# A change to a kernel

A Trainium2 kernel in Tile. Each change is traced through the code before it is run; then its result is given, and at the end why.

## The inputs

From the reference program:

~~~python
D_MODEL = 1024
BATCH = 1
SEQ = 256
DEPTH = 2
GRID_W = 64
CTX_LEN = 256
D_MIX = 1024
HEAD_DIM = 64
EPS = 1e-6
A_GROUPS = 4
A_WIDTH = A_GROUPS * HEAD_DIM
CHUNK = 128
B_HEADS = 8
B_KV_HEADS = 2
B_GROUP = B_HEADS // B_KV_HEADS
B_WIDTH = B_HEADS * HEAD_DIM
B_KV_WIDTH = B_KV_HEADS * HEAD_DIM
Q_BLOCK = 128
ATTN_SCALE = HEAD_DIM ** -0.5
ROPE_THETA = 10000.0
HALF_ROT = HEAD_DIM // 2
ROPE_FREQS = HALF_ROT // 2
C_HEADS = 4
C_WIDTH = C_HEADS * HEAD_DIM
M_CHUNK = 128
F_BIAS_LO = 3.0
F_BIAS_HI = 6.0
SPLIT_SIZES = (A_WIDTH, A_WIDTH, A_WIDTH,
               B_WIDTH, B_KV_WIDTH, B_KV_WIDTH, B_WIDTH,
               C_WIDTH, C_WIDTH, C_WIDTH, C_WIDTH, C_WIDTH, 4 * C_HEADS)
D_IN = 3 * A_WIDTH + 2 * B_WIDTH + 2 * B_KV_WIDTH + 5 * C_WIDTH + 4 * C_HEADS
N_MIXERS = 2
N_A_LAYERS = (DEPTH + 1) // 2
N_B_LAYERS = DEPTH // 2
ATTN_SCALE_2 = HEAD_DIM ** -0.5
A_DILATED = ((128, 1), (512, 4), (2048, 16))
A_N_GROUPS = 3
B_HEADS_2 = D_MODEL // HEAD_DIM
def setup_inputs(seed=0):
    out = dict(first_inputs(seed))
    for name, value in second_inputs(seed + 1).items():
        if name != "x":
            out[name + "_2"] = value
    return out
def setup_inputs(seed=0):
    import zlib
    import numpy as np
    out = dict(_drawn_inputs(seed))
    spreads = {}
    factors = {'b_ada': 4.506,
     'g_norm': 5.502,
     'b_s': 8.0,
     'g_q': 8.0,
     'g_k': 8.0,
     'g_head': 8.0,
     'norm_mix_2': 8.0,
     'norm_ffn_2': 4.813,
     'rel_bias_2': 4.696,
     'a_q_norm_2': 8.0,
     'a_k_norm_2': 8.0,
     'b_f_bias_2': 8.0,
     'b_q_norm_2': 8.0,
     'b_k_norm_2': 8.0,
     'router_group_b_2': 7.751,
     'router_expert_b_2': 8.0}
    for name, (base, spread) in spreads.items():
        noise = np.random.default_rng([zlib.crc32(name.encode()), seed]).standard_normal(out[name].shape)
        drawn = base * np.exp(spread * noise) if base else spread * noise
        out[name] = __import__('jax').numpy.asarray(drawn.astype(out[name].dtype))
    for name, factor in factors.items():
        out[name] = (out[name] * factor).astype(out[name].dtype)
    return out
~~~

## The kernel

This version passes the check below. Parts that the changes do not touch are left out, as marked.

~~~python
import math
from collections import deque
from contextlib import ExitStack
import numpy as np
import concourse.bass as bass
import concourse.tile as tile
from concourse import mybir
F32 = mybir.dt.float32
F16 = mybir.dt.float16
BF16 = mybir.dt.bfloat16
I32 = mybir.dt.int32
AF = mybir.ActivationFunctionType
OP = mybir.AluOpType
# ... lines 14 to 16 left out
WS = 256.0
# ... lines 18 to 105 left out
    at = [(g * 3 + k) * D + hf * 512 for hf in range(2) for g in range(3) for k in range(3)]
    w["a_w_in"] = np.stack([blocks(wa[:, c:c + 512]) for c in at])
    at = [k * D + hf * 512 for hf in range(2) for k in range(3)]
# ... lines 109 to 149 left out
    o, at = {}, 0
# ... lines 151 to 154 left out
class Stage:
    nw2, nw1, nh1, nk4, nraw = 6, 5, 6, 4, 4
    def __init__(self, ctx, tc, ap, coff, poff, loff):
# ... lines 158 to 160 left out
        self.rp = ctx.enter_context(tc.tile_pool(name="raw", bufs=1))
        self.wp = ctx.enter_context(tc.tile_pool(name="wts", bufs=1))
        self.dp = ctx.enter_context(tc.tile_pool(name="dr", bufs=1, space=bass.MemoryType.DRAM))
        self.wk = ctx.enter_context(tc.tile_pool(name="wk", bufs=1))
        self.sm = ctx.enter_context(tc.tile_pool(name="sm", bufs=1))
        self.mp = ctx.enter_context(tc.tile_pool(name="main", bufs=1))
        self.psb = {"mm": 2, "tr": 2, "s": 2, "o": 1, "ad": 1}
        self.pp = ctx.enter_context(tc.tile_pool(name="ps", bufs=1, space=PSUM))
# ... lines 169 to 176 left out
    def ps(self, tag, dt=F32):
        return self.pp.tile([128, 512], dt, name="ps_" + tag, tag=tag, bufs=self.psb[tag])
    def raw(self):
        return self.rp.tile([128, 4, 512], F32, name="raw", tag="raw", bufs=self.nraw)
    def big(self, dt=F32, shape=(8, 256)):
        return self.mp.tile([128, *shape], dt, name="big", tag="big", bufs=2)
    def qk(self, dt=F16, shape=(4, 4, 256)):
        return self.mp.tile([128, *shape], dt, name="qk", tag="qk", bufs=2)
# ... lines 185 to 192 left out
    def w2(self, n, shape=(512,)):
        return self._w(n, "w2", 512, shape, F32, self.nw2)
    def w1(self, n, shape=(256,)):
        return self._w(n, "w1", 256, shape, F32, self.nw1)
# ... lines 197 to 199 left out
        return self.wk.tile([128, D], F32, name=n, tag="k4", bufs=self.nk4)
    def k4h(self, n):
        return self.wk.tile([128, 2, D], F16, name=n, tag="k4", bufs=self.nk4)
# ... lines 203 to 208 left out
    def small(self, n, w, bufs=2):
# ... lines 210 to 220 left out
    def act(self, out, in_, func, **kw):
        return self.nc.scalar.activation(out, in_, func, **kw)
# ... lines 223 to 228 left out
    def stt(self, out, a, s, b, op0, op1):
        return self.nc.vector.scalar_tensor_tensor(out, a, s, b, op0=op0, op1=op1)
# ... lines 231 to 237 left out
        p = self.ps("mm").rearrange("p (a n) -> p a n", a=4)
# ... lines 239 to 257 left out
    def hilo(self, hi, lo, src, scale=1.0):
        self.act(hi, src, AF.Copy, scale=scale)
        if isinstance(scale, float) and scale == 1.0:
            self.tt(lo, src, hi, OP.subtract)
        else:
            self.stt(lo, src, scale, hi, OP.mult, OP.subtract)
# ... lines 264 to 267 left out
    def lane(self, name, gens, depth=2):
        if name not in self.lanes:
            self.lanes[name] = (deque(), deque(), depth)
            self.turn.append(name)
# ... lines 272 to 278 left out
    def step(self, force=False):
        for _ in range(len(self.turn)):
# ... lines 281 to 283 left out
            while len(act) < depth and wait:
                act.append(wait.popleft())
            if act and (force or act[0][1] <= self.clock):
                e = act.popleft()
                if self.advance(e):
                    act.append(e)
# ... lines 290 to 311 left out
    def after(self, g):
        self.posts.append([g, self.clock])
    def settle(self, force=False):
        old, self.posts = self.posts, []
        keep = []
        for e in old:
            if not (force or e[1] <= self.clock) or self.advance(e):
                keep.append(e)
# ... lines 320 to 327 left out
    def setup(self):
# ... lines 329 to 338 left out
        cs = self.w1("cs")[:, :24].rearrange("p (c k) -> p c k", c=3)
        o, _ = self.poff["c1"]
        src = self.params[:, o:o + 24].rearrange("p (c k) -> p c k", c=3)
        self.act(cs, src, AF.Tanh, scale=0.5)
        self.stt(cs, cs, 1.0, src, OP.add, OP.mult)
# ... lines 344 to 356 left out
    def wtile(self, tag, shape=(4, 512), dt=F16):
        return self.wp.tile([128, *shape], dt, name=tag, tag=tag, bufs=4)
    def fetch(self, src, halves=range(2)):
        raws = []
        for hf in halves:
# ... lines 362 to 364 left out
            raws.append(raw.rearrange("p (k n) -> p k n", k=4))
        return raws
    def split_w(self, wh, wl, raw, on=None):
        self.act(wh, raw, AF.Copy, scale=WS)
        (on or self.nc.vector).scalar_tensor_tensor(wl, raw, WS, wh, op0=OP.mult, op1=OP.subtract)
    def conv_steps(self, raws, halves, n=2):
        for raw in raws:
            wh, wl = self.wtile("wh"), self.wtile("wl")
            halves.append((wh, wl))
            N = raw.shape[2]
            for k in range(0, 4, n):
                self.split_w(wh[:, k:k + n, :N], wl[:, k:k + n, :N], raw[:, k:k + n])
                yield
    def conv(self, raws, n=2):
        halves = []
        for _ in self.conv_steps(raws, halves, n):
            pass
        return halves
    def load_w(self, src):
        halves, raws = [], self.fetch(src)
        self.convq.append((halves, self.conv_steps(raws, halves)))
        return halves
    def need(self, w):
        while any(h is w for h, _ in self.convq):
# ... lines 389 to 395 left out
    def proj_k(self, o, x, T, w, n0, n1, k, start, stop):
        xh, xl = x
        t = slice(T * 128, T * 128 + 128)
        wh, wl = w[k // 4]
        self.mm(o, xh[:, k, t], wh[:, k % 4, n0:n1], start, False)
        self.mm(o, xh[:, k, t], wl[:, k % 4, n0:n1], False, False)
        self.mm(o, xl[:, k, t], wh[:, k % 4, n0:n1], False, stop)
    def proj(self, x, T, w, n0, n1, post, n=0, a=0, ks=range(8)):
        self.need(w)
        p = self.ps("mm")
# ... lines 406 to 437 left out
    def ada_feat(self, blk, l, v0, gname, res):
        w = self.ap["w_ada" if blk == 0 else "w_ada_2"][l]
        def done(p):
            sb = self.w2("adasb")
            self.act(sb, p, AF.Copy)
# ... lines 443 to 448 left out
            for r in range(2) if blk == 0 else (2,):
# ... lines 450 to 452 left out
                self.stt(a, m[:, 1], 1.0, self.P(f"{gname}_{l}"), OP.add, OP.mult)
                res.append((a, m[:, 0]))
        return self.ada(blk, [(w[:, v0 * D:(v0 + 2) * D], 4)], None, done)
    def ada_quarters(self, gname, res):
        w, z, n = self.ap["w_ada_0"], self.cz, D // 4
        for r in range(2):
            m = self.cp.tile([128, 2, 8], F32, name=f"mod000{r}")
            a = self.cp.tile([128, 8], F32, name=f"modA000{r}")
            res.append((a, m[:, 0], m[:, 1]))
        for h in range(4):
# ... lines 463 to 473 left out
            sb = self.w1("adasb")
            self.act(sb[:64], p[:64, :n], AF.Copy)
# ... lines 476 to 481 left out
            for r, (a, sh, sc) in reversed(list(enumerate(res))):
                self.tt(sc[:, c], qv[:, 1, :, r], bias[:, 1, c], OP.add)
                self.stt(a[:, c], sc[:, c], 1.0, self.P(f"{gname}_0")[:, c], OP.add, OP.mult)
                self.tt(sh[:, c], qv[:, 0, :, r], bias[:, 0, c], OP.add)
            yield
    def mod_pair(self, xs, T, mods, xT, h):
# ... lines 488 to 493 left out
        v = self.w2("nv")
        for k in range(2):
            kk, c = 2 * h + k, slice(256 * k, 256 * k + 256)
            if k:
                self.ts(v[:, c], p[:, c], A[:, kk:kk + 1], OP.mult, B[:, kk:kk + 1], OP.add)
            else:
                self.act(v[:, c], p[:, c], AF.Identity, scale=A[:, kk:kk + 1], bias=B[:, kk:kk + 1])
        vv = v.rearrange("p (k w) -> p k w", k=2)
        xh, xl = (t[:, 2 * h:2 * h + 2, T * 128:T * 128 + 256] for t in xT)
        self.act(xh, vv, AF.Copy)
        self.tt(xl, vv, xh, OP.subtract)
    def ada_gate(self, blk, parts, scales, res):
        nc = self.nc
        wn, bn = ("w_ada", "b_ada") if blk == 0 else ("w_ada_2", "b_ada_2")
        segs = [(self.ap[wn][l][:, v * D:(v + 1) * D], 2) for l, v in parts]
        def bias():
            brow = self.w2("brow")
            for i, (l, v) in enumerate(parts):
                for j in range(2):
                    q = 32 * (2 * i + j)
                    nc.sync.dma_start(brow[q:q + 1, :], self.ap[bn][l:l + 1, v * D + j * 512:v * D + j * 512 + 512])
            return brow
        def done(p):
            sb = self.w2("adasb")
            for i, (l, v) in enumerate(parts):
                self.act(sb[64 * i:64 * i + 64], p[64 * i:64 * i + 64], AF.Copy, scale=scales[i])
            for i, (l, v) in enumerate(parts):
                for r in range(2 if blk == 0 and l == 0 else 1):
                    scr = self.dp.tile([1, D], F32, name=f"gs{blk}{l}{v}{r}")
                    for j in range(2):
                        q = 32 * (2 * i + j) + r + 2 * blk
                        nc.sync.dma_start(scr[:, j * 512:(j + 1) * 512], sb[q:q + 1, :])
                    res[l, v, r] = scr
        return self.ada(blk, segs, bias, done)
    def gate_bc(self, scr, n, g=None):
        if g is None:
            g = self.w2("gate")
        self.nc.gpsimd.dma_start(g, bass.AP(tensor=scr.tensor, offset=scr.offset + n * 512, ap=[[0, 128], [1, 512]]))
        return g
    def rstd_row(self, x, out):
        sq = self._w("sq", "w2", D, (D,), BF16, self.nw2)
        ss = self.small("ss", 1, 4)
        self.act(sq, x, AF.Square, scale=1.0 / 32, accum_out=ss)
        self.rpow(out, ss, EPS)
    def square(self, T, n, x):
        if n == 0:
            self.ssq[T] = self.small("ssq", 2, 4)
        sq = self._w("sqh", "w1", 512, (512,), BF16, self.nw1)
        self.act(sq, x, AF.Square, scale=1.0 / 32, accum_out=self.ssq[T][:, n:n + 1])
    def rstd2(self, T, r=None):
        ss = self.ssq[T]
        if r is None:
            r = self.small("rs", 1, 4)
        s = self.small("ss", 1, 4)
        self.stt(s, ss[:, 0:1], EPS, ss[:, 1:2], OP.add, OP.add)
        self.rpow(r, s, None)
        return r
    def normed(self, T, x):
        r = self.rstd2(T)
        y = self.k4("xn")
        a = self.ts(y[:, 0:512], x[:, 0:512], r, OP.mult)
        b = self.act(y[:, 512:1024], x[:, 512:1024], AF.Copy, scale=r)
        self.tail = (a.ins, b.ins)
        return y
    def xhat(self, x, inplace=False):
        r = self.small("rs", 1, 4)
        self.rstd_row(x, r)
        y = x if inplace else self.k4("xn")
        self.ts(y, x, r, OP.mult)
        return y
    def mod_T(self, xn, mods, xT, T):
        A, B = mods
        c = slice(T * 128, T * 128 + 128)
        for k0 in (0, 4):
            p = self.ps("tr")
            half = xn[:, k0 * 128:k0 * 128 + 512]
            half = half.rearrange("p (k n) -> p k n" if isinstance(xT, tuple) else "p (n k) -> p k n", k=4)
            for k in range(4):
                self.tr(p[:, k * 128:(k + 1) * 128], half[:, k])
            if isinstance(xT, tuple):
                v = self.w2("nv")
                out = [v[:, k * 128:(k + 1) * 128] for k in range(4)]
            else:
                out = [xT[:, k0 + k, c] for k in range(4)]
# ... lines 578 to 584 stand in the diff
            if isinstance(xT, tuple):
                xh, xl = xT
                vv = v.rearrange("p (k w) -> p k w", k=4)
                self.nc.vector.tensor_copy(xh[:, k0:k0 + 4, c], vv)
                self.nc.gpsimd.tensor_tensor(xl[:, k0:k0 + 4, c], vv, xh[:, k0:k0 + 4, c], op=OP.subtract)
    def head_rstd(self, p, H, eps_scale, sq=None):
        if sq is None:
            sq = self.w2("hsq", (H, 64)) if H > 4 else self.w1("hsq", (H, 64))
        ss = self.small("hss", H, 3)
        self.act(sq.rearrange("p h d -> p (h d)"), p, AF.Square, scale=0.125)
        self.nc.vector.tensor_reduce(ss, sq, axis=AX.X, op=OP.add)
        r = self.small("hr", H, 3)
        self.rpow(r, ss, EPS * eps_scale)
        return r
    def head_scale(self, out, x, r, H):
        self.late_pool = self.nc.gpsimd.tensor_tensor(out, x, r, op=OP.mult).ins
    def resid(self, dst, p, gt, on=None):
        t = self.w2("rsd")
        self.tt(t, p, gt, OP.mult)
        (on or self.nc.vector).tensor_tensor(dst, dst, t, op=OP.add)
    def y_T(self, y, T, k0):
        n = y.shape[1] // 128
        q = self.ps("tr")
        for k in range(n):
            self.tr(q[:, k * 128:(k + 1) * 128], y[:, k * 128:(k + 1) * 128])
        c = slice(T * 128, T * 128 + 128)
        qq = q[:, :n * 128].rearrange("p (k t) -> p k t", k=n)
        self.hilo(self.yT[0][:, k0:k0 + n, c], self.yT[1][:, k0:k0 + n, c], qq, 1.0 / 16)
    def silu(self, out, p):
        self.act(out, p, AF.Tanh, scale=0.5 / WS)
        self.stt(out, out, 1.0, p, OP.add, OP.mult)
    def logsig(self, a, z, w, s):
        nc = self.nc
        self.act(z, a, AF.Abs)
        self.act(z, z, AF.Exp, scale=-1.0)
        self.ts(w, z, 2.0, OP.add)
        nc.vector.reciprocal(w, w)
        self.tt(z, z, w, OP.mult)
        self.tt(w, z, z, OP.mult)
        self.ts(s, w, 1.0 / 17, OP.mult, 1.0 / 15, OP.add)
        for k in (13, 11, 9, 7, 5, 3, 1):
            self.tt(s, s, w, OP.mult)
            self.ts(s, s, 1.0 / k, OP.add)
        self.tt(s, s, z, OP.mult)
        self.ts(a, a, 0.0, OP.min)
        self.stt(a, s, -2.0, a, OP.mult, OP.add)
class Block1(Stage):
    def layer_w(self, l):
        return [self.ap[f"w_{n}_{l}"] for n in SEQ] + [self.ap[f"w_out_{l}"][n] for n in range(2)]
    def layer(self, l, xT, W, order, load_x, gates, follow, last, first=None):
        nc, sm, lp = self.nc, self.sm, self.mp
        ap = self.ap
        full = range(2) if l else range(4)
        K = self.layer_w(l)
        W = dict(enumerate(W))
        def load(i):
            W[i] = self.load_w(K[i])
        k8_ = self.x4(F32, (4, 256))
        ck, cq = self.x4(F16, (2, 2, 512)), self.x4(F16, (2, 2, 512))
        kv = self.x4(F16, (4, 512))
        sz_, gc_ = self.x4(F32, (4, 256)), self.x4(F32, (4, 256))
        qTs = [self.x4(F16, (4, 512)) for _ in range(2)]
        m16 = self.qk(F16, (4096,))
        m32 = self.qk(F32, (2048,))
        cgs = lp.tile([128, 4, 2, 64], F32, name="cgs", tag="cgs")
        tabs = {}
        def tables():
            for m, nm in enumerate("qk"):
                cg, sg = cgs[:, 2 * m], cgs[:, 2 * m + 1]
                self.tt(cg, self.C("cos" + nm).rearrange("p (t d) -> p t d", t=2),
                        self.P(f"g{nm}r_{l}")[:, None, :].to_broadcast([128, 2, 64]), OP.mult)
                self.tt(sg, self.C("sin" + nm).rearrange("p (t d) -> p t d", t=2),
                        self.P(f"g{nm}s_{l}")[:, None, :].to_broadcast([128, 2, 64]), OP.mult)
                tabs[nm] = (cg, sg)
        gqc = lp.tile([128, 1], F32, name="gqc8", tag="gqc8")
        self.ts(gqc, self.P(f"gqc_{l}"), 0.125, OP.mult)
        def rope(x, H, T, nm, o, t2):
            cg, sg = tabs[nm]
            self.tt(o, x, cg[:, T][:, None, :].to_broadcast([128, H, 64]), OP.mult)
            xv = x.rearrange("p h (c e f) -> p h c e f", c=2, e=2)
# ... lines 665 to 676 left out
        self.yT = tuple(yTs)
        done = set()
        KPOS = [256, 384, 0, 128]
        def post_kv(p, T):
            self.stt(G[:, T, :], p[:, 256:272], 1.0 / WS, self.P(f"bg_{l}"), OP.mult, OP.add)
            kn = self.w1("kn", (2, 64))
            r = self.head_rstd(p[:, 0:128], 2, WS * WS, kn)
            self.hilo(vh[:, T, :], vl[:, T, :], p[:, 128:256], 1.0 / WS)
            pv = p[:, 0:128].rearrange("p (h d) -> p h d", d=64)
            rb = r[:, :, None].to_broadcast([128, 2, 64])
            if T < 2:
                rope(pv, 2, T, "k", kn, self.w1("rt", (2, 64)))
# ... lines 689 to 711 left out
        def post_ckv(p, T):
            self.act(k8[T], p[:, :256], AF.Copy, scale=0.125 / WS)
            self.hilo(cvh[:, T, :, 0:64], cvl[:, T, :, 0:64],
                      p[:, 256:512].rearrange("p (h d) -> p h d", d=64), 1.0 / WS)
# ... lines 716 to 718 left out
        def post_cq(p, T):
            qs = self.w1("cqs")
            self.act(qs, p[:, :256], AF.Copy, scale=1.0 / WS)
            self.act(gc[T], p[:, 256:512], AF.Tanh, scale=0.5 / WS)
            yield 2.5
            to_T(qs, cqTh, cqTl, T)
        def post_z(p, T):
            t = self.w1("szc")
            self.silu(t, p[:, 0:256])
            self.silu(sz[T], p[:, 256:512])
            self.stt(gc[T], gc[T], 1.0, t, OP.add, OP.mult)
# ... lines 730 to 736 left out
        def post_q(p, T):
            o = self.w2("qo", (8, 64))
            r = self.head_rstd(p, 8, WS * WS, o)
            qs = self.w2("qs")
            self.act(qs, p, AF.Copy)
            v = "p (a j) d -> p a j d"
            x = qs.rearrange("p (h d) -> p h d", d=64)
            if T < 2:
                t2 = self.w2("rt", (8, 64))
# ... lines 746 to 759 left out
        def post_bz(p, T):
            t = self.w2("szb")
            self.silu(t, p)
            yb = ybs[T]
            self.stt(yb, yb, 0.5 / WS, t, OP.mult, OP.mult)
# ... lines 765 to 772 left out
        for i, nm in enumerate(SEQ):
            if nm == "gmlp":
                wsr = self.w2("wsr")
# ... lines 776 to 778 left out
                self.hilo(ws2[0], ws2[1], wsr, WS)
# ... lines 780 to 782 left out
            for n, T in enumerate(order if nm in ("kv", "ckv") or i == 0 and first else full):
# ... lines 784 to 795 left out
                self.proj(xT, T, W[i], 0, 272 if nm == "kv" else 512, lambda p, T=T: posts[nm](p, T), stages[nm], 1)
# ... lines 797 to 804 left out
        for r in g:
            t = self.x4(F32, (2, 512))
            pre.append([self.gate_bc(r, n, t[:, n]) for n in range(2)])
# ... lines 808 to 815 left out
        raws, nxt = [], []
        for T in full:
            self.until(lambda: (T, 0) in done and (T, 1) in done and (T, 2) in done)
            with self.tc.issue_after(self.late_pool):
                res[T] = load_x(T)
            for n in range(2):
                tail = (T, n) >= (full[-2], 1)
                if (T, n) == (full[-2], 1):
                    raws = self.fetch(last[0])
                self.proj(self.yT, T, W[7 + n], 0, 512, lambda p, T=T, n=n: post_o(p, T, n), 8, 0 if tail else 1)
                if T == full[-1]:
                    nxt.append(self.conv(raws))
                    if n == 0:
                        raws = self.fetch(last[1])
        return nxt
    def attention(self, T, q, kTh, kTl, vh, vl, ybs):
# ... lines 832 to 836 left out
        def pair(j):
# ... lines 838 to 843 left out
            for a in range(2):
                mx = self.small("mx", 1, 4)
                nc.vector.tensor_reduce(mx, s[a][:, :nk], axis=AX.X, op=OP.max, negate=True)
                e = self.w2("e")
                self.act(e[:, :nk], s[a][:, :nk], AF.Exp, bias=mx, scale=1.0, accum_out=den[:, 4 * a + j:4 * a + j + 1])
                es.append(e)
            yield 2.8
            eT = []
            for a in range(2):
# ... lines 853 to 858 left out
                eT.append((eh, el))
# ... lines 860 to 880 left out
    def gmlp(self, l, T, p, wsh, wsl, sz, done):
        nc = self.nc
        u = self.w2("gu")
        t = self.w2("gt")
        self.act(u, p, AF.Copy, scale=1.0 / WS)
        self.act(t, p, AF.Square, scale=1.0 / WS)
        self.ts(t, t, 0.044715, OP.mult, 1.0, OP.add)
        self.tt(t, t, u, OP.mult)
        self.act(t, t, AF.Tanh, scale=math.sqrt(2.0 / math.pi))
        self.stt(u, t, 1.0, u, OP.add, OP.mult)
# ... lines 891 to 894 left out
        xc = self.w1("xc", (4, 64))
        self.tt(xc, v, mu[:, :, None].to_broadcast([128, 4, 64]), OP.subtract)
        r = self.head_rstd(xc.rearrange("p g d -> p (g d)"), 4, 4.0)
        uz = self.w1("uz")
        self.stt(uz, u[:, :256], 0.25 / WS, sz, OP.mult, OP.mult)
        yield 5.0
        vn = self.w1("vn", (4, 64))
# ... lines 902 to 904 left out
        self.act(vnh, vn, AF.Copy)
        self.tt(vnl, vn, vnh, OP.subtract)
# ... lines 907 to 911 left out
        ya = self.w1("ya")
        self.stt(ya.rearrange("p (g d) -> p g d", d=64), s[:, :256].rearrange("p (g d) -> p g d", d=64),
                 1.0 / WS, self.P(f"bs_{l}")[:, :, None].to_broadcast([128, 4, 64]), OP.mult, OP.add)
# ... lines 915 to 918 left out
    def mlstm(self, l, G, k8, kTh, kTl, qTh, qTl, cvh, cvl, gc, full, done, m16, m32):
# ... lines 920 to 929 left out
        def stab():
# ... lines 931 to 938 left out
            for i2 in range(2):
# ... lines 940 to 950 left out
                for i in (2 * i2, 2 * i2 + 1):
                    o = 256 * (i % 2)
                    X.append(self.w2("X")[0:64].rearrange("p (n t) -> p n t", n=4))
                    M.append(self._w("M", "h1", 256, (2, 128), F32, self.nh1)[0:64])
# ... lines 955 to 958 left out
            for i in range(4):
# ... lines 960 to 974 left out
                self.act(Xi[:, 0], Mi[:, 0], AF.Exp, scale=-1.0, bias=mprev)
                self.act(Xi[:, 1], mt, AF.Exp, scale=-1.0)
# ... lines 977 to 998 left out
        def state(i):
            Xc = saved[i][1]
            kws = []
            for d in range(2):
                T = (FO[i], BO[i])[d]
                kw = self.w1("kw", (4, 64))
# ... lines 1005 to 1008 left out
                self.act(kwh, kw, AF.Copy)
                self.tt(kwl, kw, kwh, OP.subtract)
                kws.append((T, kwh, kwl))
# ... lines 1012 to 1032 left out
            self.tt(nl, CTn, nh, OP.subtract)
# ... lines 1034 to 1036 left out
        def out(T, d):
# ... lines 1038 to 1041 left out
            if d == 0:
# ... lines 1043 to 1049 left out
                for a in range(2):
                    self.act(sv[:, a], ps[a][:, :256].rearrange("p (j t) -> p j t", j=2), AF.Copy)
# ... lines 1052 to 1058 left out
            P = self.w2("P")
# ... lines 1060 to 1067 left out
            num = self.w2("num", (4, 65))
# ... lines 1069 to 1089 left out
            self.stt(dn, num[:, :, 64], -1.0, num[:, :, 64], OP.mult, OP.max)
# ... lines 1091 to 1093 left out
            if d == 0:
                cur["h"] = self.w1("hs", (4, 64))
                self.tt(cur["h"], num[:, :, 0:64], dnb, OP.mult)
                return
            h2 = self.w1("h2", (4, 64))
# ... lines 1099 to 1101 left out
            yc = self.w1("yc")
            self.stt(yc, h2.rearrange("p h d -> p (h d)"), 0.25 / WS, gc[T], OP.mult, OP.mult)
# ... lines 1104 to 1110 left out
    def run(self):
# ... lines 1112 to 1127 left out
        xs, K0, xT = {}, self.layer_w(0), [xtiles()]
        ada = self.ada_quarters("gn", m0)
        next(ada)
        W = [self.conv(self.fetch(K0[0], [0]))]
        xs[2] = self.xhat(loader(rows)(2, nc.sync), inplace=True)
        next(ada)
        for T in (3, 0, 1):
            xs[T] = self.xhat(loader(rows)(T, nc.sync), inplace=True)
        p0 = {T: self.ps(t) for T, t in ((2, "mm"), (3, "mm"), (0, "s"), (1, "s"))}
        for h in range(4):
            for T in (2, 0):
                self.mod_pair(xs, T, m0[T // 2], xT[0], h)
                if T:
                    next(ada, None)
                for t in (T, T + 1):
                    for k in (2 * h, 2 * h + 1):
                        self.proj_k(p0[t][:, :272], xT[0], t, W[0], 0, 272, k, k == 0, k == 7)
                if T:
                    next(ada, None)
                if h == 0 and T:
                    raws = self.fetch(K0[0], [1])
            if h == 0:
                W[0] += self.conv(raws)
            if h == 2:
                W.append(self.load_w(K0[1]))
                self.setup_rest()
        b1 = 16.0 / WS
        self.adaq.append(self.ada_gate(0, [(0, 2), (1, 2)], [b1, b1], st["g"]))
        self.adaq.append(self.ada_feat(0, 1, 0, "gn", st["m1"]))
        self.adaq.append(self.ada_feat(1, 0, 0, "nm", st["m", 0]))
        def gates0():
            while len(st["m1"]) < 2:
                self.tick(0, 1)
            xT.append(xtiles())
            return st["g"][0, 2, 0], st["g"][0, 2, 1]
        def follow0(T, x):
# ... lines 1164 to 1167 left out
            self.mod_T(xn, st["m1"][T // 2], xT[1], T)
            self.done.add(("x", T))
        W = self.layer(0, xT[0], W, (2, 3, 0, 1), loader(rows), gates0, follow0, self.layer_w(1)[:2], p0)
        self.adaq.append(self.ada_gate(1, [(0, 2), (0, 5)], [b1, 1.0], st["g", 0]))
        self.adaq.append(self.ada_feat(1, 0, 3, "nf", st["f", 0]))
        gf = []
        def gates1():
# ... lines 1175 to 1178 left out
            for n in range(2):
                gf.append(t[:, n])
# ... lines 1181 to 1183 left out
            self.xT = (x2[:, 0], x2[:, 1])
            return (st["g"][1, 2, 0],)
        def follow1(T, x):
            r = self.rstd2(T)
            for n in range(2):
                c = slice(n * 512, n * 512 + 512)
                self.stt(x[:, c], x[:, c], r, gf[n], OP.mult, OP.mult)
# ... lines 1191 to 1194 left out
            self.mod_T(xn, st["m", 0][0], self.xT, T)
            self.done.add(("x", T))
        self.W01 = self.layer(1, xT[1], W, (0, 1, 2, 3), loader(xd), gates1, follow1,
                              [self.ap["a_w_in"][n] for n in range(2)])
class Block2(Block1):
    def run2(self):
# ... lines 1201 to 1222 left out
        b1 = 16.0 / WS
        for i in range(2):
            if i == 0:
                self.adaq.append(self.ada_feat(1, 1, 0, "nm", st["m", 1]))
                self.adaq.append(self.ada_gate(1, [(1, 2), (1, 5)], [b1, 1.0], st["g", 1]))
# ... lines 1228 to 1246 left out
    def mixer(self, i):
        st = self.st
        if i:
            x2 = self.x2()
            self.xT = (x2[:, 0], x2[:, 1])
            self.done = set()
        xT = self.xT
        mods = st["m", i][0]
        def norm(T):
            with self.tc.issue_after(self.ada_last):
                self.mod_T(self.xn[T], mods, xT, T)
            self.done.add(("x", T))
            yield
        if i == 0:
            wo = self.dilated(xT)
        else:
            wo = self.fox(xT, norm)
# ... lines 1264 to 1306 left out
    def qk2(self, xT, w, gain, hi, lo, n):
        def post(p, T):
            r = self.head_rstd(p, 8, WS * WS)
            qn = self.w2("qn2")
            self.act(qn, p, AF.Copy)
# ... lines 1312 to 1319 left out
        def tile_(T):
            self.proj(xT, T, w, 0, 512, lambda p: post(p, T), n, 1)
# ... lines 1322 to 1327 left out
        for T in range(2):
# ... lines 1329 to 1331 left out
    def v2(self, xT, w, n):
        t = self.x4(F16, (2, 2, 512))
        hi, lo = t[:, 0], t[:, 1]
        def post(p, T):
            self.hilo(hi[:, T], lo[:, T], p, 1.0 / WS)
            yield
        for T in range(2):
            self.proj(xT, T, w, 0, 512, lambda p, T=T: post(p, T), n, 1)
        return hi, lo
    def attn2(self, q, k, v, bias, nm, den, U, tail, extra=None):
# ... lines 1342 to 1344 left out
        def pair(j):
# ... lines 1346 to 1356 left out
            for p, h in zip(s, hs):
                e = self.w2("e2")
                bt = bias(h)
                for T, (c0, c1) in enumerate(spans):
                    nc.vector.tensor_tensor_reduce(e[:, c0:c1], p[:, c0:c1], bt[:, 256 - (c1 - c0):256], op0=OP.add,
                                                   op1=OP.min, scale=-1.0, scalar=1e38, accum_out=nm[:, T, h:h + 1])
                for T, (c0, c1) in enumerate(spans):
                    self.act(e[:, c0:c1], e[:, c0:c1], AF.Exp, scale=-1.0, bias=nm[:, T, h:h + 1],
                             accum_out=den[:, T, h:h + 1])
                es.append(e)
            yield 2.5
            eT = []
            for a in range(2):
# ... lines 1370 to 1375 left out
                eT.append((eh, el))
                yield (1.0, 1.8)[a]
            for a, h in enumerate(hs):
# ... lines 1379 to 1388 left out
                if hh == 3:
                    self.act(U[:, :, b4 * 4:b4 * 4 + 4, :], ov, AF.Copy)
                if not a:
                    yield 0.3
                elif j == 3:
                    yield from tail()
        return [pair(j) for j in range(4)]
    def dilated(self, xT):
# ... lines 1397 to 1406 left out
        def merge(hf, g, Us):
# ... lines 1408 to 1414 left out
            w0, w1 = sm16("w0"), sm16("w1")
            self.tt(w0, mm, NM[:, 0, :, hs], OP.subtract)
            self.tt(w1, mm, NM[:, g, :, hs], OP.subtract)
            self.act(w0, w0, AF.Exp)
            self.act(w1, w1, AF.Exp)
# ... lines 1420 to 1422 left out
            self.tt(t, w1, DN[:, g, :, hs], OP.mult)
# ... lines 1424 to 1426 left out
            else:
                nc.vector.reciprocal(Z, Z)
                self.tt(w0, w0, Z, OP.mult)
                self.tt(w1, w1, Z, OP.mult)
            for T in range(2):
                on = nc.vector if g == 2 and T == 0 else nc.gpsimd
                on.tensor_tensor(Us[0][:, T], Us[0][:, T], w0[:, T, :, None].to_broadcast([128, 8, 64]), op=OP.mult)
                self.tt(Us[g][:, T], Us[g][:, T], w1[:, T, :, None].to_broadcast([128, 8, 64]), OP.mult)
# ... lines 1435 to 1452 left out
        for hf in range(2):
            Us = []
            for g in range(3):
# ... lines 1456 to 1458 left out
                q, qt = self.qk2(xT, W.pop(n), self.g8["a"], qk[:, 0], qk[:, 1], 4)
                k, kt = self.qk2(xT, W.pop(n + 1), self.P("ak"), qk[:, 2], qk[:, 3], 4)
# ... lines 1461 to 1473 left out
                v = self.v2(xT, W.pop(n + 2), 5)
# ... lines 1475 to 1477 left out
                Us.append(u)
# ... lines 1479 to 1481 left out
    def fox(self, xT, norm):
# ... lines 1483 to 1489 left out
        W[0] = self.W0
        wr = self.w1("wfr", (8, 16))
        nc.sync.dma_start(wr.rearrange("p k n -> p (k n)"), self.ap["b_w_f"])
        with self.tc.issue_after(self.tail[0]), self.tc.issue_after(self.tail[1]):
# ... lines 1494 to 1496 left out
        def ft(T):
            def post(p):
                self.stt(lf[:, T], p, 1.0 / WS, self.L("bf"), OP.mult, OP.add)
                yield
            self.proj(xT, T, wf, 0, 16, post)
        NC = self.mp.tile([128, 256], BF16, name="nc3", tag="nc3")
        s3 = self.mp.tile([128, 16], BF16, name="s3", tag="s3")
        def forget():
            tz = self.w1("lz", (3, 32))
            tz = [tz[:, a] for a in range(3)]
            self.logsig(lf.rearrange("p t h -> p (t h)"), *tz)
            l3 = self.w1("l3", (6, 32)).rearrange("p (t a) h -> p t a h", t=2)
# ... lines 1509 to 1517 left out
            cs = self.w1("cs2")
            lv = self._w("lv", "w1", 512, (256,), BF16, self.nw1)
            nc.vector.memset(NC, 0.0)
            self.ts(cs[:96], c[:96, :256], -1.0, OP.mult)
            for a in range(3):
# ... lines 1523 to 1525 left out
                if a < 2:
                    self.tt(cs[:96], cs[:96], lv[:96], OP.subtract)
# ... lines 1528 to 1542 left out
        for hf in range(2):
            qk = self.qk()
            q, qt = self.qk2(xT, W.pop(n), self.g8["b"], qk[:, 0], qk[:, 1], 4)
            k, kt = self.qk2(xT, W.pop(n + 1), self.P("bk"), qk[:, 2], qk[:, 3], 4)
# ... lines 1547 to 1558 left out
            v = self.v2(xT, W.pop(n + 2), 5)
# ... lines 1560 to 1566 left out
    def x_T(self, T, n):
# ... lines 1568 to 1571 left out
        self.act(self.fT[:, 4 * n:4 * n + 4, T * 128:T * 128 + 128], p.rearrange("p (k t) -> p k t", k=4), AF.Copy)
# ... lines 1573 to 1583 left out
    def router(self, T, r):
# ... lines 1585 to 1593 left out
        lt = self.w1("lt")[:, :128]
# ... lines 1595 to 1598 left out
        self.stt(lg, p[:, :20], r, self.rb, OP.mult, OP.add)
        v = lg.rearrange("p (g e) -> p g e", g=5)
        df, rk = self.w1("df")[:, :80].rearrange("p (g a b) -> p g a b", g=5, a=4), tl("rk", 5, 4)
        after = self.L("tie")[:, None].to_broadcast([128, 5, 16])
        self.tt(df, v[:, :, None, :].to_broadcast([128, 5, 4, 4]), v[:, :, :, None].to_broadcast([128, 5, 4, 4]),
                OP.subtract)
# ... lines 1605 to 1612 left out
        self.stt(sel.rearrange("p (g e) -> p g e", g=4), rk[:, 1:5], 1.5, gb, OP.is_lt, OP.mult)
        self.rt[T] = (lg, rk, gb, sel)
    def gates(self, T, out):
# ... lines 1616 to 1624 left out
        for a in range(2):
            self.stt(ts_, rk[:, 1:5], float(a), gb, OP.is_equal, OP.mult)
# ... lines 1627 to 1629 left out
        self.tt(d, v[:, 1:2], v[:, 0:1], OP.subtract)
        self.act(d, d, AF.Exp)
        self.stt(w, d, 1.0, gs, OP.add, OP.mult)
# ... lines 1633 to 1635 left out
        self.stt(g, rk[:, 1:5], 0.0, g, OP.is_equal, OP.add)
        self.stt(g, g, w, gb, OP.mult, OP.mult)
    def split_x(self, T, r):
        hi, lo = self.nhl[T] = [self._w("nhl", "w2", 1024, (1024,), F16, self.nw2) for _ in range(2)]
        x = self.x[T]
        self.act(hi, x, AF.Copy, scale=r)
        if T == 0:
            self.split_lo(T, r)
    def split_lo(self, T, r):
        hi, lo = self.nhl[T]
        self.stt(lo, self.x[T], r, hi, OP.mult, OP.subtract)
# ... lines 1647 to 1654 left out
    def onehot(self, c, T, half=None):
# ... lines 1656 to 1671 left out
    def moe_gu(self, i, P, part=range(8)):
# ... lines 1673 to 1682 left out
    def moe_dn(self, i, P):
        ws = self.W2["dn", P] = []
        for a in range(2):
            t = (self.qk(F32, (8, 256)) if P % 2 else self.big()).rearrange("p (f n) d -> p f (n d)", f=2)
            self.nc.sync.dma_start(t, self.ap["w_down"][i, 2 * P + a].rearrange("(p f) n -> p f n", p=128))
            ws.append(t)
    def moe(self, i):
        nc, tc = self.nc, self.tc
        ap, st = self.ap, self.st
        CAP = 64
# ... lines 1693 to 1696 left out
        with tc.issue_after(self.last_mm):
            self.gather0(0)
            self.warm(5)
        with tc.issue_after(self.last_mm):
            self.place(1)
        oh = self.onehot(0, 1, 0)
        with tc.issue_after(oh.ins):
            self.split_lo(1, self.rx[:, 1:2])
        self.gather0(1)
        def modulate(d, p, k, n):
            if n % 2:
                return self.act(d, p, AF.Identity, scale=A[:, k:k + 1], bias=B[:, k:k + 1])
            return self.ts(d, p, A[:, k:k + 1], OP.mult, B[:, k:k + 1], OP.add)
        def gather(c, half=None):
            h, n = (0, 256) if half is None else (128 * half, 128)
            if c not in xg:
                xg[c] = [self.wtile(t, (4, 256), F32) for t in ("wh", "wl")]
# ... lines 1714 to 1721 left out
        xg[0] = [self.wtile(t, (4, 256), F32) for t in ("wh", "wl")]
# ... lines 1723 to 1725 left out
        with tc.issue_after(ins.ins):
# ... lines 1727 to 1732 left out
        ones128 = self.onesh.to_broadcast([128, 128])
        self.mm(cps[:, 0:16], ones128, sel[0], True, False)
        self.mm(cps[:, 0:16], ones128, sel[1], False, True)
        cmax = self.keep("cmax", 1)
        nc.vector.tensor_reduce(cmax, cps[:, 0:16], axis=AX.X, op=OP.max)
        cnt = self.mp.tile([1, 1], I32, name="cnt", tag="cnt")
        nc.vector.tensor_copy(cnt, cmax[0:1])
        g3 = self.keep("g3", 2, 16, 3, dt=F16)
        gr = self.w1("grest", (2, 16))
        with tc.issue_after(ins.ins):
            for T in range(2):
                self.gates(T, self.gr[:, T])
        nc.vector.tensor_copy(gr, self.gr)
        for a in range(3):
            nc.vector.tensor_copy(g3[:, :, :, a], gr)
            if a < 2:
                self.tt(gr, gr, g3[:, :, :, a], OP.subtract)
        gs = self.keep("gs", 8)
        OHT = []
        def oh1(P, T):
            c = 256 * T + 128 * (P % 2)
            return OH[P // 2][:, c:c + 128]
        def slots():
            gp = self.ps("tr")
            for P in range(8):
                for T in range(2):
                    self.mm(gp[:, P * 6:P * 6 + 6], oh1(P, T),
                            g3[:, T, 2 * P:2 * P + 2].rearrange("p e a -> p (e a)"), T == 0, T == 1)
            gs3 = self.keep("gs3", 8, 2, 3)
            nc.vector.tensor_copy(gs3.rearrange("p a e b -> p (a e b)"), gp[:, :48])
            for e in range(2):
                r = slice(64 * e, 64 * e + 64)
                self.tt(gs[r], gs3[r, :, e, 0], gs3[r, :, e, 1], OP.add)
                self.tt(gs[r], gs[r], gs3[r, :, e, 2], OP.add)
            for P2 in range(4):
                q = self.ps("tr", F16)
                for P in (2 * P2, 2 * P2 + 1):
                    for T in range(2):
                        n = (P - 2 * P2) * 2 + T
                        nc.tensor.transpose(q[:, n * 128:(n + 1) * 128], oh1(P, T), self.identh)
                if P2 % 2 == 0:
                    OHT.append(self._w("OHT", "w2", 1024, (1024,), F16, self.nw2))
                self.act(OHT[-1][:, P2 % 2 * 512:P2 % 2 * 512 + 512], q, AF.Copy)
        Y, up, ohs = {}, {}, {}
        def gate_up(P):
            p = up[P] = self.ps("mm")
            wg = W.pop(("gu", P))
            x = xg[P // 2]
            for k in range(8):
                for a in range(2):
                    xs = slice((2 * (P % 2) + a) * CAP, (2 * (P % 2) + a) * CAP + CAP)
                    self.mm(p[64 * a:64 * a + 64].rearrange("p (m n) -> p m n", m=2), x[k // 4][:, k % 4, xs], wg[a][k], k == 0, k == 7,
                            tile_position=(0, 64 * a))
            return self.last_mm
        def down(P, n, hT):
            wd = W["dn", P] if n == 0 else W.pop(("dn", P))
            oh = ohs[P]
            o = self.ps("tr")
            for f in range(2):
                for a in range(2):
                    self.mm(o[64 * a:64 * a + 64], hT[:, f * 128 + 64 * a:f * 128 + 64 * a + 64],
                            wd[a][:, f, n * 512:n * 512 + 512], f == 0, f == 1, tile_position=(0, 64 * a))
            self.hilo(oh[:, 0, n * 512:n * 512 + 512], oh[:, 1, n * 512:n * 512 + 512], o, gs[:, P:P + 1])
        def scatter(P, ns):
            oh = ohs[P]
            for n in ns:
                for T in range(2):
                    if P == 0:
                        Y[T, n] = self.ps({(0, 0): "ad", (0, 1): "s", (1, 0): "o", (1, 1): "s"}[T, n])
                    for m in range(2):
                        c = 256 * (P % 4) + 128 * T
                        ins = self.mm(Y[T, n], OHT[P // 4][:, c:c + 128], oh[:, m, n * 512:n * 512 + 512], P == 0 and m == 0,
                                P == 7 and m == 1)
            return ins.ins
        def close(n):
            for T in range(2):
                c = slice(n * 512, n * 512 + 512)
                x = self.x[T][:, c]
                self.resid(x, Y[T, n], gb[n], nc.gpsimd if n == 0 else None)
                if i == 0:
# ... lines 1813 to 1818 stand in the diff
        gather(0, 1)
        gather(1)
# ... lines 1821 to 1826 stand in the diff
            t = self.w1("mt")
            self.act(t, p[:, :256], AF.Tanh, scale=0.5)
            self.stt(t, t, 1.0, p[:, :256], OP.add, OP.mult)
            h = self.w1("mh")
# ... lines 1831 to 1835 stand in the diff
            if P < 6:
                self.moe_gu(i, P + 2)
            if P == 7:
                with tc.issue_after(up_last):
                    scatter(P - 1, (0,))
            q = self.ps("tr")
            hv = h.rearrange("p (n f) -> p f n", f=2)
            for f in range(2):
                self.tr(q[:, f * 128:(f + 1) * 128], hv[:, f])
            hT = self.w1("mhT")
            self.act(hT, q[:, :256], AF.Copy)
# ... lines 1847 to 1853 stand in the diff
            elif P:
                scatter(P - 1, range(2))
            ohs[P] = self.k4h("oh")
            for n in range(2):
                down(P, n, hT)
            if P < 6:
                self.moe_dn(i, P + 2)
        self.xn = {}
        scatter(7, (0,))
        close(0)
        ins = scatter(7, (1,))
        close(1)
        if i == 0:
            self.adaq.append(self.ada_feat(1, 1, 3, "nf", st["f", 1]))
            self.adaraw.extend([self.raw, self.raw] + 2 * [lambda: self.big(F32, (4, 512))])
            with tc.issue_after(ins):
                self.tick(0, 4)
            self.ada_last = self.last_mm
    def overflow(self, i, cnt, CAP):
        nc, tc, ap, st, fT = self.nc, self.tc, self.ap, self.st, self.fT
        rv = nc.values_load(cnt, min_val=0, max_val=256)
        with tc.If(rv > CAP):
            for T in range(2):
                xn = self.k4("og")
                self.ts(xn, self.x[T], self.rx[:, T:T + 1], OP.mult)
                self.mod_T(xn, st["f", i][0], fT, T)
            over = self.small("over", 32, 1).rearrange("p (t e) -> p t e", t=2)
            for T in range(2):
                self.stt(over[:, T], self.posh[:, T], CAP + 0.5, self.gr[:, T], OP.is_gt, OP.mult)
            with tc.For_i(0, 16, 1) as e:
                raws = []
                for q in range(4):
                    t = self.wtile(("wh", "wl")[q % 2], (1024,), F32)
                    nc.sync.dma_start(t, ap["w_gu"][i, ds(e, 1)].rearrange("a p n -> p (a n)")[
                        :, q * 1024:q * 1024 + 1024])
                    raws.append(t.rearrange("p (m j n) -> p j m n", m=2, j=2))
                gc = self.small("gcol", 2)
                nc.vector.tensor_copy(gc[:, :, None], over[:, :, ds(e, 1)])
                hTs = []
                for T in range(2):
                    p = self.ps("tr")
                    for k in range(8):
                        self.mm(p.rearrange("p (m n) -> p m n", m=2), fT[:, k, T * 128:T * 128 + 128],
                                raws[k // 2][:, k % 2], k == 0, k == 7)
                    t = self.w1("mt")
                    self.act(t, p[:, :256], AF.Tanh, scale=0.5)
                    self.stt(t, t, 1.0, p[:, :256], OP.add, OP.mult)
                    h = self.w1("mh")
                    self.stt(h, t, 0.5, p[:, 256:512], OP.mult, OP.mult)
                    self.ts(h, h, gc[:, T:T + 1], OP.mult)
                    q = self.ps("tr")
                    for f in range(2):
                        self.tr(q[:, f * 128:(f + 1) * 128], h[:, f * 128:(f + 1) * 128])
                    hTs.append(self.w1("ohT"))
                    self.act(hTs[T], q[:, :256], AF.Copy)
                wd = []
                for f in range(2):
                    t = self.wtile(("wh", "wl")[f], (2, 512), F32)
                    nc.sync.dma_start(t.rearrange("p a n -> p (a n)"),
                                      ap["w_down"][i, ds(e, 1)].rearrange("a (f p) n -> p (a f) n", p=128)[:, f, :])
                    wd.append(t)
                for T in range(2):
                    for n in range(2):
                        y = self.ps("tr")
                        for f in range(2):
                            self.mm(y, hTs[T][:, f * 128:f * 128 + 128], wd[f][:, n], f == 0, f == 1)
                        g = self.gate_bc(st["g", i][i, 5, 0], n, self.k4("og")[:, :512])
                        self.resid(self.x[T][:, n * 512:(n + 1) * 512], y, g)
def build(tc, ap, coff, poff, loff):
    with ExitStack() as es:
        b = Block2(es, tc, ap, coff, poff, loff)
        b.run()
        b.run2()
def kernel(**inputs):
    import concourse.bacc as bacc
    from concourse.bass_utils import run_bass_kernel_spmd
    a = {n: np.asarray(v) for n, v in inputs.items()}
    P, C = param_arrays(a), const_arrays()
    poff, pn = offsets(P)
    coff, cn = offsets(C)
    L = late_arrays(a)
    loff, ln = offsets(L)
    poff["_n"], coff["_n"], loff["_n"] = pn, cn, ln
    arrs = {
        "params": np.concatenate(list(P.values()), 1),
        "consts": np.concatenate(list(C.values()), 1),
        "late": np.concatenate(list(L.values()), 1),
        "x": a["x"][0], "ctx": a["ctx"][0],
        "w_s": a["w_s"].transpose(0, 3, 1, 2).reshape(2, 128, 512),
        "bias2": dilated_bias(a["rel_bias_2"]),
        "w_down": a["w_down_2"], **weight_arrays(a),
        "w_ada_2": a["w_ada_2"], "b_ada_2": a["b_ada_2"],
    }
    for n in ("w_ada", "b_ada", "g_final"):
        arrs[n] = a[n]
    arrs = {n: np.ascontiguousarray(v) for n, v in arrs.items()}
    nc = bacc.Bacc("TRN2", target_bir_lowering=False, num_devices=1)
    ap = {n: nc.dram_tensor("in_" + n, v.shape, mybir.dt.from_np(v.dtype), kind="ExternalInput").ap()
          for n, v in arrs.items()}
    ap["out"] = nc.dram_tensor("out_x", (256, D), F32, kind="ExternalOutput").ap()
    with tile.TileContext(nc) as tc:
        build(tc, ap, coff, poff, loff)
    r = run_bass_kernel_spmd(nc, [{"in_" + n: v for n, v in arrs.items()}], core_ids=[0])
    return r.results[0]["out_x"].reshape(1, 256, D)
~~~

## The check

Each version is built for the chip and then run in the instruction-level simulator with its race detector on. The run must end, and the outputs must be finite and agree with the reference within bounds. A version can fail by a data race, a semaphore race, a deadlock, NaN or inf, wrong values, a read of memory that it has not written, or a refusal by the build. The simulator fills memory that was never written with NaN and refuses most reads of bytes that still belong to an earlier tile. Tile gives a tile its slot at its first write; tiles of one tag take their slots in the order in which the code first writes them, while other ready work may be reordered; a deadlock over slots is found when the kernel is built. The race detector takes semaphore waits and drains, with what follows from them, as order. Queue order serves between TensorE's matmuls and transposes, except in the row-tile case below; on another engine it does not order a compute instruction's write after an earlier compute instruction's read, whatever the distance. It also counts as data races, when nothing orders them, two engines on one PSUM bank and 32-partition quadrant, reads included; two matmuls from different row tiles of one tiling mode into one bank and quadrant; and two Pool instructions in which different Q7 cores both read or both write the same 16 partitions, the cores being counted from each operand's start partition. A wait on an engine's compute instruction covers its earlier compute instructions. Most reads of SBUF or PSUM bytes last written under another tensor's name are refused, padding included.

## Change 1, to the kernel above

~~~diff
--- before.py
+++ after.py
@@ -578,7 +578,7 @@
             for k in range(4):
                 kk = k0 + k
                 src = p[:, k * 128:(k + 1) * 128]
-                if k % 2 and T and not isinstance(xT, tuple):
+                if k % 2 and (T or isinstance(xT, tuple)):
                     self.ts(out[k], src, A[:, kk:kk + 1], OP.mult, B[:, kk:kk + 1], OP.add)
                 else:
                     self.act(out[k], src, AF.Identity, scale=A[:, kk:kk + 1], bias=B[:, kk:kk + 1])
@@ -1813,6 +1813,9 @@
                     self.square(T, n, x)
                     if n:
                         self.xn[T] = self.normed(T, self.x[T])
+                        with tc.issue_after(self.tail[0]):
+                            for k in (2 * T, 2 * T + 1):
+                                self.stt(wl0[:, k], raws[1][:, k], WS, wh0[:, k], OP.mult, OP.subtract)
                 else:
                     nc.sync.dma_start(ap["out"][T * 128:(T + 1) * 128, c], x)
         gate_up(0)
@@ -1821,7 +1824,6 @@
         slots()
         for P in range(8):
             if P == 4:
-                self.overflow(i, cnt, CAP)
                 gb = [self.gate_bc(st["g", i][i, 5, 0], n) for n in range(2)]
             p = up.pop(P)
             t = self.w1("mt")
@@ -1831,6 +1833,8 @@
             self.stt(h, t, 0.5, p[:, 256:512], OP.mult, OP.mult)
             if P < 7:
                 up_last = gate_up(P + 1)
+            if P == 4:
+                self.overflow(i, cnt, CAP)
             if P < 2:
                 gather(P + 2)
             if P < 6:
@@ -1847,7 +1851,11 @@
             if P == 6 and i == 0:
                 raws = self.fetch(ap["b_w_in"][0])
             if P == 7 and i == 0:
-                self.W0 = self.conv(raws, 1)
+                self.W0 = self.conv(raws[:1], 1)
+                wh0, wl0 = self.wtile("wh"), self.wtile("wl")
+                self.W0.append((wh0, wl0))
+                for k in range(4):
+                    self.act(wh0[:, k], raws[1][:, k], AF.Copy, scale=WS)
             if P == 7:
                 with tc.issue_after(up_last):
                     scatter(P - 1, (1,))
@@ -1904,7 +1912,7 @@
                     q = self.ps("tr")
                     for f in range(2):
                         self.tr(q[:, f * 128:(f + 1) * 128], h[:, f * 128:(f + 1) * 128])
-                    hTs.append(self.w1("ohT"))
+                    hTs.append(self.w2("ohT", (256,)))
                     self.act(hTs[T], q[:, :256], AF.Copy)
                 wd = []
                 for f in range(2):
~~~

### Trace

1. The hunks, in order.
 - `mod_T`: the odd-`k` Vector branch now also runs when `xT` is a tuple. It touches PSUM tag "tr" and the w2 tile `nv`.
 - `close`: for `i == 0`, `n == 1`, four `stt` writes to `wl0`, two per `T`, from `raws[1]` and `wh0`, behind `self.tail[0]`.
 - The `P == 4` head: `self.overflow` is taken out, and `gb` stays.
 - After `gate_up(P + 1)`: `self.overflow` is put back at `P == 4`.
 - `P == 7`: `conv(raws[:1], 1)`, new tiles `wh0`, `wl0`, and four ACT writes to `wh0`.
 - `overflow`: `ohT` moves from tag w1 to tag w2.

2. `mod_T`, which cases change? The old test was `k % 2 and T and not isinstance(xT, tuple)`. The new one is `k % 2 and (T or isinstance(xT, tuple))`. For a non-tuple both reduce to `k % 2 and T`. For a tuple, k = 1 and 3 move from ACT to Vector. `self.act(... AF.Identity, scale=A, bias=B)` and `self.ts(... OP.mult, A, OP.add, B)` both form p*A + B with the same `kk`, and the difference is rounding only. The operands are one fp32 PSUM input, two `[128,1]` pointer scalars of one tensor family, and an SBUF output. The Trainium skill's PSUM page allows one PSUM tensor input on Vector and does not count pointer scalars. It is legal.

3. Do ACT and Vector now meet on one PSUM bank? Each "tr" tile is one bank, with k = 0, 2 read by ACT and k = 1, 3 by Vector. The PSUM page makes even two reads a collision. Tile's bank tracker serializes any pair of engines on the same bank of one tensor, reads included, so the four reads get waits. The next readers of `v` are `tensor_copy(xh[...], vv)` on Vector and the Pool subtract, and they depend through the tile on all four writes. All 512 columns are written before `vv` is read. Closed.

4. Does `self.ada_last` in `norm` constrain the new Vector work? `issue_after` adds edges only to instructions on that instruction's engine, here TensorE. The transposes still come first and Vector waits on their output. Closed.

5. `wh0`, `wl0`: who writes them before each read? At `P == 7`, `for k in range(4): self.act(wh0[:, k], raws[1][:, k], AF.Copy, scale=WS)` writes all four blocks. In `close(1)`, T = 0 writes `wl0` blocks 0 and 1, and T = 1 writes blocks 2 and 3. The formula `raws[1]*WS - wh0` equals that of `split_w`. The pair is appended after the result of `conv(raws[:1], 1)`, so `self.W0` keeps two pairs in order, as `w[k // 4]` expects. Its reader is `W[0] = self.W0` in `fox`, reached in mixer 1 after `moe(0)` ends. All bytes are written by then.

6. Are the Python names bound? `raws`, `wh0` and `wl0` are locals of `moe`, read by the nested `close`. They are assigned at P = 6 and P = 7 when `i == 0`, and `close(1)` comes after the loop. With `i == 1` the branch in `close` goes to the `else`. `raws` comes from `fetch`, which appends `[128, 4, 512]` views, so `raws[1][:, k]` and `wl0[:, k]` are both `[128,512]`. Closed.

7. The edge behind `self.tail[0]`: `normed(T, ...)` runs on the line before and sets `self.tail = (a.ins, b.ins)`, where `a` is `self.ts`. The new `stt` instructions are on Vector too. The edge runs from an earlier instruction to later ones in code order. Could it form a cycle? The `ts` needs `rstd2`, x and a k4 slot, none of which waits for `wl0`. No cycle.

8. Slots for the longer lives. `raws[1]` holds a raw slot until `close(1)`, T = 1. Printed fetches in between: none. `self.adaraw.extend([self.raw, self.raw] ...)` and its `tick` come after `close(1)`. For "wl" (4 slots), `xg[0..3]` filled four, and xg[0..2] are released by gate_up(5). At P = 7 the conv takes one and `wl0` another. The order of first writes is conv's wl, then `wl0`, with no printed wl tile between them. Closed.

9. `overflow` after `gate_up(5)`: do its reads and writes still hold? It reads `cnt`, `self.rx`, `self.posh`, `self.gr`, and the st gates, all produced before the loop. It adds into `self.x`, read next by `close`. The lines crossed are the `gb` loads, t, h and gate_up(5); none writes `self.x`. Values are the same. `up_last` is the value returned at P = 6, so `last_mm` changing in the If does not touch the P = 7 edges.

10. PSUM across the If: "mm" holds up[5], while p of P = 4 was consumed by `h`. Overflow uses only "tr". The tile `q = self.ps("tr")` of P = 4 comes after it. Y holds ad, s, s and o. Two "tr" slots are available, as the overflow loop needs.

11. Tag w1 (`nw1 = 5`): `h` of P = 4 now lives across the If, since `hv` is transposed afterwards. Inside one pass: mt, mh, mt, mh, which makes 4 + 1 = 5. The `ohT` pair no longer adds to it. It fits even with no release.

12. Tag w2 (`nw2 = 6`), now the tight one. Live at the If: `OHT[0]` and `OHT[1]` (1024 F16 each, used by scatter to P = 7), and `gb[0]` and `gb[1]`, now allocated before the overflow. That is 4. `ohT` for T = 0 and 1 make 6. Then `resid` asks for `t = self.w2("rsd")`, a seventh. Is this a deadlock?

13. Following the loop: y(0,0) takes one "tr" slot and its two matmuls run; its `rsd` waits for a w2 slot. y(0,1) takes the other "tr" slot, as the q of T = 1 was freed by the copy into `hTs[1]`. Its matmuls need only `hTs[0]`, `wd[0]` and `wd[1]`, so they are ready while `rsd` waits. They are the last readers of `hTs[0]`, which then releases its slot. rsd(0,0) takes it, y(0,0) frees, and y(1,0) follows. rsd(0,1) reuses the slot once the first `dst` add is done. The last matmuls on `hTs[1]` free another. The wait is on work that does not itself wait on `rsd`, so there is no cycle.

14. Is any other w2 tile live there? The `nhl` pairs (4 tiles) are read by the gathers; the last are gather(2) and gather(3) at P = 0 and 1, well before P = 4. The gather body is left out, but `gather(P + 2)` only runs for `P < 2`. Whether a queued ada generator holds a w2 tile across P = 4 cannot be read from the printed lines. The shape `(256,)` under w2 is smaller than 512 words, like `num` with (4, 65) = 260.

15. Remaining tags in the If. "wh"/"wl": 3 each per pass; xg[3] alone is live, as xg[2] ended with gate_up(5), so 3 slots are free, one more than before. k4 (4 slots): ohs[3] is live until `scatter(3)`, which followed the overflow before the change too; two `og` and then gate `og` tiles rotate through the other three, less the two that `self.x[0]` and `self.x[1]` hold. Closed.

16. Weighing: step 2 gives equal values and step 3 has waits. Steps 5 and 6 show `wl0` complete before `fox`. The riskiest access is the `rsd` tile against six w2 slots; it is closed by y(0,1)'s matmuls being free to run and releasing `hTs[0]`. No fault follows from the printed lines, so the forecast is a pass, with some doubt left for w2 holders in omitted lines.

Verdict before the run: it passes the check (chance of passing: 82 in 100).

### Result

The version deadlocked.

~~~text
DeadlockException: Deadlock detected!
Tile ohT_10601 (needed by I-10517, BassTileConditionalBlock from kernel.py::1883) is waiting for a slot of tag 'w2' of pool 'wk' (bufs=6); only 3 of that tag's slots are held (by OHT_10117, gate_10477, gate_10479), but this control-flow block can't start until as many are free as its body uses.
Tile big_10695 (needed by I-10696, InstDMACopy from kernel.py::1687) is waiting for a slot of tag 'big' (without tag= or offset=, a tile's tag is its name) of pool 'main' (bufs=2); all of that tag's slots are held by big_10403, big_10405.
Tile ps_mm_10774 (needed by I-10775, InstMatmult from kernel.py::234) is waiting for a slot of tag 'mm' of pool 'ps' (bufs=2); all of that tag's slots are held by ps_mm_10486, ps_mm_10704.
Tile qk_10765 (needed by I-10766, InstDMACopy from kernel.py::1687) is waiting for a slot of tag 'qk' (without tag= or offset=, a tile's tag is its name) of pool 'main' (bufs=2); all of that tag's slots are held by qk_10473, qk_10475.
Tile raw_10952 (needed by I-10953, InstDMACopy from kernel.py::364) is waiting for a slot of tag 'raw' (without tag= or offset=, a tile's tag is its name) of pool 'raw' (bufs=4); all of that tag's slots are held by raw_10796, raw_10798, raw_10921, raw_10927.
If the tiles on a line above must be live at the same time, raise bufs= for their tag or give some of them another tag.
  line 1962, in kernel: with tile.TileContext(nc) as tc:
~~~

## Trying a fix

The first message line sets the block at kernel.py::1883, `overflow`'s `tc.If`, against tag w2: six slots, three held by `OHT_10117`, `gate_10477` and `gate_10479`, so three are free and its body uses more. The body creates two `ohT` and four `rsd` tiles. Steps 12 and 13 relied on slots being recycled inside, but the block first needs its whole count free. Moving `ohT` to w2 raised that count; moving `overflow` behind the `gb` loads put both gates under it. The waits on big, mm, qk and raw likely follow from the stalled loop. The repair tried here lowers both sides. `gb` belongs after `overflow`, as before. Returning `ohT` to w1 risks the same count while `h` lives; h1 has six slots and already carries 256-wide F32 `M` tiles.

~~~diff
--- before.py
+++ after.py
@@ -1824,6 +1824,4 @@
         slots()
         for P in range(8):
-            if P == 4:
-                gb = [self.gate_bc(st["g", i][i, 5, 0], n) for n in range(2)]
             p = up.pop(P)
             t = self.w1("mt")
@@ -1836,4 +1834,5 @@
             if P == 4:
                 self.overflow(i, cnt, CAP)
+                gb = [self.gate_bc(st["g", i][i, 5, 0], n) for n in range(2)]
             if P < 2:
                 gather(P + 2)
@@ -1913,5 +1912,5 @@
                     for f in range(2):
                         self.tr(q[:, f * 128:(f + 1) * 128], h[:, f * 128:(f + 1) * 128])
-                    hTs.append(self.w2("ohT", (256,)))
+                    hTs.append(self._w("ohT", "h1", 256, (256,), F32, self.nh1))
                     self.act(hTs[T], q[:, :256], AF.Copy)
                 wd = []
~~~

In w2 only the two `OHT` tiles can now precede the block, leaving four slots for its four `rsd` tiles. In w1 the four `mt` and `mh` tiles plus the live `h` make five. The two `ohT` tiles fit h1 unless left-out work holds more than four of its six slots. `gb` is still loaded before `close`. The remaining risk is that h1 count, or a later fault in `wl0` or `raw` that the deadlock hid; a pass is likely. Chance of passing: 82 in 100.

The patched version passed the check.

The run confirms that the patched version builds and passes, though it was not run on a chip. It cures the slot shortage and keeps `overflow` after `gate_up(5)`. It gives up issuing the `gb` loads ahead of the block and the w2 home of `ohT`. Neither hunk was run alone, so neither is proven necessary or sufficient. The room in h1 was a guess at left-out lines, which the pass supports. No other printed place needs mending.

## Why change 1 failed

The rule that decides the case is that a Tile `If` is scheduled as one discrete unit, and the message adds that it cannot start until the slots its body uses are free. Releases inside the body come too late. How Tile counts the body is not printed; the refusal shows only a need above the slots then free. The need is not simply the number of tiles created: the kernel above passed with six w1 tiles in this body (two each of `mt`, `mh` and `ohT`) and five w1 slots.

The holders also cannot leave first. The gates are read in `close`, whose `resid` writes its product into an `rsd` tile of tag w2 that is first written after the block's own w2 tiles. The remaining `OHT` is likely `OHT[1]`, read from `scatter(4)` on, and that needs an `oh` tile of tag k4 that is first written after the block's own `og` tiles.

Before change 1, `overflow` preceded the `gb` loads and `ohT` did not draw on w2, which protected the `rsd` lines.

On a chip. The build stops while the instructions are being ordered, so no program exists and nothing reaches a chip.

The trace in hindsight. Step 13 went wrong: "so there is no cycle". It let `rsd` take slots as `hTs[0]` and `hTs[1]` were released inside the body, without asking whether the block may start and draw slots one at a time. Reading `with tc.If(rv > CAP):` as one unit, and setting the body's six w2 tiles beside those held across it, would have shown the risk of a shortage before the run.

Step 12 put the suspicion in the right place but counted four holders where the message shows three. One `OHT` was already free, likely because `scatter(3)`, later in the code, ran ahead of the block.

Step 11 made the right kind of count for w1, with no release assumed. Step 15 shares the gap of step 13 for k4: it lets the `og` tiles "rotate through the other three" without asking what must be free when the block starts. The message names no k4 shortage, and the patched version passed with k4 untouched. Step 16's forecast rested on step 13.

To carry over. When a change moves a Tile `If` past allocations that outlive it, or moves a tile of its body to another tag, and the body uses no tile of that tag that already holds a slot, count for that tag the slots held across the block plus what the whole body uses (at most all the slots that the tag has), since the block then starts only when as many as the body uses are free together.
